# A change to a kernel

A Trainium2 kernel in raw Bass. Each change is traced through the code before it is run; then its result is given, and at the end why.

## The inputs

From the reference program:

~~~python
D_MODEL = 1024
BATCH = 1
SEQ = 1024
DEPTH = 1
CTX_LEN = 256
GRID_W = 64
MIX_WIDTH = D_MODEL
HY_WIDTH = MIX_WIDTH // 2
HG_WIDTH = MIX_WIDTH - HY_WIDTH
HG_HEADS = 4
HG_HEAD_DIM = HG_WIDTH // HG_HEADS
HY_ORDER = 2
HY_SHORT = 3
HY_BANDS = 16
HY_POS_DIM = 2 * HY_BANDS + 1
HY_FILTER_HIDDEN = 64
HY_DECAY_TARGET = 1e-2
HY_FAST_DECAY = 0.3
HY_SLOW_DECAY = 1.5
HY_WINDOW_SHIFT = 0.05
CHUNK = 64
N_EXPERTS = 16
CAPACITY_FACTOR = 2
EXPERT_FF = 2 * D_MODEL
IN_COLS = 3 * HY_WIDTH + 5 * HG_WIDTH
EPS = 1e-6
DEPTH_2 = 2
MIX_W = D_MODEL
FOURIER_W = MIX_W // 4
FOURIER_GROUPS = 4
FOURIER_GD = FOURIER_W // FOURIER_GROUPS
POOL_W = MIX_W // 4
POOL_WINDOWS = (2, 4, 8, 16)
POOL_GD = POOL_W // len(POOL_WINDOWS)
ATTN_W = MIX_W - FOURIER_W - POOL_W
QK_DIM = 64
V_DIM = 2 * QK_DIM
N_HEADS = ATTN_W // V_DIM
QK_W = N_HEADS * 2 * QK_DIM
Q_BLOCK = 128
ROPE_THETA = 10000.0
A_OFF = 0
B_OFF = A_OFF + FOURIER_W
Q_OFF = B_OFF + POOL_W
K_OFF = Q_OFF + QK_W
def setup_inputs(seed=0):
    out = dict(first_inputs(seed))
    for name, value in second_inputs(seed + 1).items():
        if name != "x":
            out[name + "_2"] = value
    return out
def setup_inputs(seed=0):
    import zlib
    import numpy as np
    out = dict(_drawn_inputs(seed))
    spreads = {}
    factors = {'ctx': 8.0,
     'c_ctx': 8.0,
     'hy_conv_b': 5.138,
     'hy_pos_b1': 3.801,
     'hy_freq1': 8.0,
     'hy_pos_b2': 3.218,
     'hy_freq2': 8.0,
     'hy_norm_g': 5.101,
     'hg_lb': 5.534,
     'hg_norm_g': 7.145,
     'norm2_g': 4.88,
     'ctx_2': 2.706,
     'norm_g_2': 4.217,
     'qk_norm_g_2': 8.0,
     'lam_vecs_2': 8.0,
     'subln_g_2': 7.177}
    for name, (base, spread) in spreads.items():
        noise = np.random.default_rng([zlib.crc32(name.encode()), seed]).standard_normal(out[name].shape)
        drawn = base * np.exp(spread * noise) if base else spread * noise
        out[name] = jnp.asarray(drawn.astype(out[name].dtype))
    for name, factor in factors.items():
        out[name] = (out[name] * factor).astype(out[name].dtype)
    return out
~~~

## The kernel

This version passes the check below. Parts that the changes do not touch are left out, as marked.

~~~python
import math
from contextlib import ExitStack, contextmanager
import concourse.bass as bass
import numpy as np
from concourse import mybir
F32 = mybir.dt.float32
F32R = mybir.dt.float32r
BF16 = mybir.dt.bfloat16
U32 = mybir.dt.uint32
ALU = mybir.AluOpType
ACT = mybir.ActivationFunctionType
AX = mybir.AxisListType.X
P = 128
D = 1024
KD = D // P
SEQ = 1024
NT = SEQ // P
CTX = 256
NC_ = CTX // P
TOK = SEQ + CTX
BANK = 512
GRID = 64
# ... lines 23 to 26 left out
HFF = 64
POS = 33
E = 16
CAP = 128
# ... lines 31 to 44 left out
        self.sem, self.n = sem, 0
# ... lines 46 to 51 left out
        self.sem, self.base = sem, 0
    def at(self, k):
        return self.base + 16 * k
    def close(self, k):
        self.base += 16 * k
class Core:
    def __init__(self, nc, io, tap):
        self.nc, self.io, self.tap = nc, io, tap
# ... lines 60 to 64 left out
        self.load = [Lane(self.sem(f"load_done_{i}")) for i in range(12)]
        self.store = [Lane(self.sem(f"store_done_{i}")) for i in range(8)]
        self.hstore = [Lane(self.sem(f"store_done_hw_{i}")) for i in range(8)]
    def sem(self, name):
        return self.stack.enter_context(self.nc.semaphore(name))
# ... lines 70 to 77 left out
class Stage:
    def __init__(self, core, name):
        self.core, self.nc, self.name = core, core.nc, name
        self.stack = ExitStack()
    def __enter__(self):
        return self
    def __exit__(self, *a):
        self.stack.close()
    def sb(self, name, shape, dt=F32):
        return self.stack.enter_context(self.nc.sbuf_tensor(f"{self.name}_{name}", shape, dt))
    def banks(self, n, dt=F32):
        return [self.stack.enter_context(self.nc.psum_tensor(f"{self.name}_bank{i}", [P, BANK], dt))
                for i in range(n)]
    def sem(self, name):
        core = self.core
        s = core.zeroed_sems.pop() if core.zeroed_sems else core.sem(f"stage_{core.n_stage_sems}_{self.name}_{name}")
        core.n_stage_sems += 1
        core.used_sems.append(s)
        return s
    def dma_sem(self, name):
        return self.core.sem(f"{self.name}_{name}")
    @contextmanager
    def block(self):
        core = self.core
        mine, core.used_sems = core.used_sems, []
        with self.nc.Block() as block:
            retired, core.retired_sems = core.retired_sems, mine
            if retired:
                @block.gpsimd
                def _(pool):
                    for s in retired:
                        pool.sem_clear(s)
            yield block
        core.zeroed_sems += retired
# ... lines 112 to 115 left out
class Parts:
    def __init__(self, st, name, shape):
        self.high, self.low = st.sb(name + "_high", shape, F32R), st.sb(name + "_low", shape, F32R)
    def __getitem__(self, key):
        return self.high[key], self.low[key]
def product(nc, out, lhs, rhs, start, stop):
    nc.tensor.matmul(out, lhs[0], rhs[0], start=start, stop=False)
    nc.tensor.matmul(out, lhs[0], rhs[1], start=False, stop=False)
    return nc.tensor.matmul(out, lhs[1], rhs[0], start=False, stop=stop)
def offsets(vec):
    at, n = {}, 0
    for name, k in vec:
        at[name] = n
# ... lines 129 to 131 left out
AT_A, N_A = offsets(VEC_A)
AT_B, N_B = offsets(VEC_B)
def vector_columns(arrays):
    cols = np.zeros((P, N_A + N_B + 4), np.float32)
    at = 0
# ... lines 137 to 143 left out
        self.core, self.nc, self.x, self.junk, self.lanes = core, core.nc, x, junk, lanes
# ... lines 145 to 149 left out
        self.core.act(act, self.nc.scalar.activation(self.junk, self.x[t], ACT.Square, accum_out=self.ss[:, t:t + 1]))
# ... lines 151 to 157 left out
    nc, io = core.nc, core.io
# ... lines 159 to 164 left out
        raw = [st.sb(f"raw{i}", [P, KD, BANK]) for i in range(RING)]
# ... lines 166 to 168 left out
        rows = [st.sb(f"rows{i}", [2, BANK]) for i in range(len(groups))]
        bias = st.sb("bias", [2, nc_])
        bank = st.banks(8)
        vecs, ident, silu_done, mods_done = (st.sem(x) for x in ("vecs", "ident", "silu", "mods"))
        lb_less, w_used, bias_added = (st.sem(x) for x in ("lb_less", "w_used", "bias_added"))
        high, low = st.sem("high"), st.sem("low")
        halves = [slice(0, KD // 2), slice(KD // 2, KD)]
# ... lines 176 to 183 left out
            def _(sp):
                sp.dma_start(core.cols[:, :], io["vectors"]).then_inc(vecs, 16)
                for i, k0, k1, lane in pieces:
                    name, l, g = groups[i]
                    sp.dma_start(raw[i][:, k0:k1, :],
                                 io[name][l, k0 * P:k1 * P, g * BANK:(g + 1) * BANK].rearrange("(k p) n -> p k n", p=P)
                                 ).then_inc(lane.sem, 16)
                    if (i, k1) == (0, KD):
                        sp.dma_start(core.ident[:, :], io["t_ident"]).then_inc(ident, 16)
                        sp.dma_start(bias[:, :], io["ada_b"][0][0:nc_].partition_broadcast(2)).then_inc(biases, 16)
                for i in range(2):
                    ahead_x(sp, i)
                ahead_w(sp)
            @block.gpsimd
            def _(pool):
                nc.gpsimd.memset(core.eps[:, :], EPS).then_inc(eps_set, 1)
# ... lines 200 to 294 left out
        self.core, self.nc = core, core.nc
        self.jobs = [("col", g) for g in self.COLS] + [("row", g) for g in self.ROWS] + [("late", i) for i in range(LATE_EARLY)]
        self.N, self.NC, self.NR = len(self.jobs), len(self.COLS), len(self.ROWS)
        self.raw = [st.sb(f"vec{i}", [P, KD // 2, BANK]) for i in range(self.SLOTS)]
        self.pick = st.sb("pick", [P, 5])
        self.acc = [[t[:, v * BANK:(v + 1) * BANK] for v in range(2)] for t in whole]
        self.rows = [junk[0:2, r * BANK:(r + 1) * BANK] for r in range(2)]
# ... lines 302 to 313 left out
        j, half = divmod(h, 2)
# ... lines 315 to 323 left out
        for to, g in self.bias_of:
# ... lines 325 to 327 left out
        kind, _ = self.jobs[j]
# ... lines 329 to 350 left out
        kind, _ = self.jobs[j]
# ... lines 352 to 372 left out
        core, c0 = self.core, 4 * self.COLS[0]
# ... lines 374 to 408 left out
    def close(self):
        for r in range(2):
            self.kept[r].close((self.N - self.NC) // 2)
# ... lines 412 to 414 left out
        self.core, self.nc = core, core.nc
        self.N = len(LATE) - LATE_MID
        self.raw = [t.rearrange("p (k n) -> p k n", n=BANK) for t in x]
        self.acc = [[t[:, v * BANK:(v + 1) * BANK] for v in range(2)] for t in whole]
        self.rows = [t[0:2, 0:BANK] for t in spent]
        self.bank = banks
        self.high, self.low = ([t[:, 4 * v:4 * v + 4, :].rearrange("p h t -> p (h t)") for v in range(2)] for t in staged)
# ... lines 422 to 424 left out
        self.picks, self.used, self.summed, self.highs, self.lows, self.finished, self.copied = (
            st.sem("next_" + k) for k in ("picks", "used", "summed", "highs", "lows", "finished", "copied"))
# ... lines 427 to 468 left out
    def finish(self, pe, j):
        if j == 0:
            pe.wait_ge(self.picks, 1)
        if j >= 2:
            pe.wait_ge(self.copied, j - 1)
        to = self.bank[j % 2][0:2, :]
        for v in range(2):
            pick = self.pick_r[:, 2 * v:2 * v + 2]
            pe.wait_ge(self.lows, 2 * j + v + 1)
            self.nc.tensor.matmul(to, pick, self.high[v], start=v == 0, stop=False)
            last = self.nc.tensor.matmul(to, pick, self.low[v], start=False, stop=v == 1)
        last.then_inc(self.finished, 1)
# ... lines 481 to 496 left out
        self.core, self.nc = core, core.nc
# ... lines 498 to 502 left out
        io = self.core.io
# ... lines 504 to 535 left out
class LateMods:
    RING, ROWS, N = 2, 2, LATE_MID
    def __init__(self, core, st, rows):
        self.core, self.nc = core, core.nc
        self.raw = [st.sb(f"raw{i}", [P, KD, BANK]) for i in range(self.RING)]
        self.rows = rows
        self.bank = st.banks(2)
        self.done, self.copied = (core.sem(f"late_{k}") for k in ("product", "rows_copied"))
# ... lines 544 to 570 left out
    def close(self):
        for r in range(self.RING):
            self.lane[r].close(len(range(r, self.N - LATE_EARLY, self.RING)))
        for r in range(self.ROWS):
            self.kept[r].close(len(range(r, self.N - LATE_EARLY, self.ROWS)))
def stage_front(core, name, segs, order, groups, rope=None, space=None, late=None, given=None, follow=False, mod=None,
                ahead=None, filter_inputs=None, vectors=False):
    nc, io = core.nc, core.io
# ... lines 579 to 585 left out
    N, G = len(jobs), len(groups)
    first, final = {}, {}
    for i, (g, _) in enumerate(jobs):
# ... lines 589 to 597 left out
    units, u = [], 0
# ... lines 599 to 602 left out
    RX, RS, NB, KP = 4, 6, 4, 4
# ... lines 604 to 627 left out
        bank = st.banks(8)
        (rms_done, xn_done, turned, out_a, out_v, split, done, copied_a, copied_v, high, low, w_free) = (
            st.sem(k) for k in ("rms", "xn", "turned", "out_a", "out_v", "split", "product", "copied_a", "copied_v",
                                "high", "low", "w_free"))
# ... lines 632 to 656 left out
        following = None
# ... lines 658 to 685 left out
                def load_x(t):
                    if t >= RX:
                        sp.wait_ge(turned, 2 * (t - RX) + 2)
                    if t == FIRST:
                        sp.wait_ge(core.scattered, 16 * E)
                    sp.dma_start(x[t % RX][:, :], tiles[t][0]).then_inc(x_lane(t)[0].sem, 16)
# ... lines 692 to 1162 left out
        self.raw = [rest[:, i * SEQ:(i + 1) * SEQ] for i in range(HY_RAW)]
# ... lines 1164 to 1173 left out
    raw, lane = hyena_raw(core, i)
# ... lines 1175 to 1177 left out
    nc, raw = core.nc, hyena_raw(core, i)[0]
# ... lines 1179 to 1184 left out
    half = SEQ // 2
    add, sub = core.hyena_start.fold[n % 2]
# ... lines 1187 to 1191 left out
def stage_filter(core, name="filter"):
    nc, io = core.nc, core.io
    HF = NT // 2
    CH = HY // P
    RS = 6
    ORDER = (4, 5, 6, 7, 2, 3, 0, 1)
    units = [(o, g, s) for o in range(2) for g in range(2) for s in ((0, 1) if o or g else (1, 0))]
# ... lines 1199 to 1215 left out
        whole, first = [st.sb(f"abs{i}", [P, 2, HY]) for i in range(2)], [wave_high[:, i * HY:(i + 1) * HY].bitcast(F32) for i in range(2)]
        acc = [st.sb(f"acc{o}", [P, HY]) for o in range(2)]
        odd = [[st.sb(f"odd{i}{j}", [P, HY]) for j in range(2)] for i in range(3)]
        half = [st.sb(f"even_odd{i}", [P, HY]) for i in range(2)]
# ... lines 1220 to 1223 left out
        bank = st.banks(8)
# ... lines 1225 to 1229 left out
        core.hyena_start = start = HyenaStart(core)
# ... lines 1231 to 1406 left out
                def sums(u):
                    o, g, s = units[u]
                    pool.wait_ge(paired, pairs(where[u, 2] + 1))
                    pool.wait_ge(copied, copies(where[u, 0] + 1))
                    e, x = total[u % 2][:, :], odd[u % 3][0][:, :]
                    for m in range(2):
                        n = 4 * u + m
                        if n >= RS:
                            pool.wait_ge(core.hstore[n % RS].sem, core.hstore[n % RS].at(n // RS))
                        a, b = (e, x) if s == 0 else (x, e)
                        nc.gpsimd.tensor_tensor(out[n % RS][:, :], a, b, ALU.subtract if m else ALU.add).then_inc(final_sum, 1)
# ... lines 1418 to 1474 left out
                def sums(u):
                    o, g, s = units[u]
                    eo, x = half[u % 2][:, :], odd[u % 3][1][:, :]
                    dve.wait_ge(copied, copies(where[u, 1] + 1))
                    for m in range(2):
                        n = 4 * u + 2 + m
                        if n >= RS:
                            dve.wait_ge(core.hstore[n % RS].sem, core.hstore[n % RS].at(n // RS))
                        a, b = (eo, x) if s == 0 else (x, eo)
                        nc.vector.tensor_tensor(out[n % RS][:, :], a, b, ALU.subtract if m else ALU.add).then_inc(final_dif, 1)
# ... lines 1485 to 1533 left out
        self.gate = flat(0, 3 * TOK)
# ... lines 1535 to 1542 left out
    for to, s in ((r0, d), (c, 1 - d)):
        last = core.nc.scalar.activation(view(to, s, [[2, TOK // 2]]), view(z, s, [[2, TOK // 2]]), ACT.Sigmoid, scale=-1.0)
# ... lines 1545 to 1548 left out
    for to, s in ((r0, d), (c, 1 - d)):
# ... lines 1550 to 1555 left out
    pairs, gates = [[2, SEQ // 2], [1, 2]], [[2, SEQ // 2], [TOK + 1, 2]]
# ... lines 1557 to 1560 left out
def stage_hyena(core, name="hyena"):
    nc, io = core.nc, core.io
    CH, TH = HY // P, SEQ // 2
    HB, FT, UN = BANK // 2, TH // P, 2 * TH // P
    RAW, RSP = 3, 2
    HELPED = range(CH + 2, 3 * CH)
    with Stage(core, name) as st:
# ... lines 1568 to 1572 left out
        at = [0]
        def take(n):
            at[0] += n
            return forward[:, at[0] - n:at[0]]
# ... lines 1577 to 1588 left out
        bank = st.banks(8)
# ... lines 1590 to 1617 left out
        with st.block() as block:
            @block.sync
            def _(sp):
# ... lines 1621 to 1623 left out
                for i in range(HY_EARLY + 1, 3 * CH):
                    if i in tables:
                        src, dst, loaded = tables[i]
# ... lines 1627 to 1638 left out
            def _(pool):
                for o in range(2):
# ... lines 1641 to 1651 left out
                    for f in range(FT):
                        F, Q = o * FT + f, o * (FT - 1) + f
# ... lines 1654 to 1900 left out
            def _(dve):
# ... lines 1902 to 1923 left out
                def sum_products(o, f):
                    n, F = UN * o + 2 * f, o * FT + f
# ... lines 1926 to 1938 left out
                def difference_products(o, f):
                    n, F = UN * o + 2 * f + 1, o * FT + f
# ... lines 1941 to 1970 left out
                def finish(n):
# ... lines 1972 to 2042 left out
def stage_hgrn(core, name="hgrn"):
    nc, io = core.nc, core.io
    H, TL, UT = HG_HEADS, NT + NC_, NT // 2
    ORDER = [[NT + c for c in range(NC_)] + list(range(NT)), [NT + c for c in reversed(range(NC_))] + list(reversed(range(NT)))]
# ... lines 2047 to 2055 left out
        core.out_raw = out_st.sb("raw", [P, 4, BANK])[:, :, :]
        core.out_y = tuple(out_st.sb(k, [P, 4, P], F32R)[:, :, :] for k in ("y_high", "y_low"))
        core.out_split = split_high[:, :, :], out_st.sb("split_low", [P, 4, BANK], F32R)[:, :, :]
    with Stage(core, name) as st:
        v = st.sb("v", [P, TL, BANK])
        mask = st.sb("mask", [P, LEVELS, P])
        S = [[st.sb(f"s{d}{i}", [P, NT, P]) for d in range(2)] for i in range(2)]
        A = [st.sb(f"a{i}", [P, NT, P]) for i in range(3)]
# ... lines 2064 to 2072 left out
        core.out_w = st.sb("out_w", [P, 4, BANK])
        q_, ksum = [head.q, q1[:, :]], [head.ksum, ksum1[:, :]]
        gate, s0, ob = head.gate, head.s0, head.ob
        out_o, out_g = head.out_o.rearrange("p (h c) -> p h c", c=P), head.out_g
        core.out_first = out_o, out_g
        core.out_hyena = head.out_hyena.rearrange("p (k t) -> p k t", t=P)
        core.out_early, core.out_piece = st.dma_sem("out_early"), st.dma_sem("out_piece")
        bank = st.banks(8)
# ... lines 2081 to 2114 left out
        with st.block() as block:
# ... lines 2116 to 2156 left out
            def _(pool):
                for h in range(H):
                    for j in range(FINE):
                        pool.wait_ge(placed, LEVELS * h + j + 1)
                        pool.wait_ge(behind, LEVELS * h + j + 1)
                        behind_product(nc.gpsimd, h, j, 1).then_inc(behind_q, 1)
                pool.wait_ge(y_high, 1)
                nc.gpsimd.tensor_tensor(core.out_y[1], core.out_hyena, core.out_y[0].bitcast(F32), ALU.subtract).then_inc(y_low, 1)
                pool.wait_ge(y_low, 1)
            @block.scalar
            def _(act):
# ... lines 2168 to 2177 left out
                def gates(h, d):
# ... lines 2179 to 2418 left out
            def _(dve):
# ... lines 2420 to 2464 left out
                def carry_state(h, k):
# ... lines 2466 to 2469 left out
                    for j, s in enumerate(batch(k)):
# ... lines 2471 to 2473 left out
                        if i == 0:
                            ins = nc.vector.tensor_copy(to, new)
                        else:
                            was = s0 if i == 1 else S[h % 2][d][:, ORDER[d][i], :]
                            ins = nc.vector.scalar_tensor_tensor(to, was, decay(d, ORDER[d][i]), new, ALU.mult, ALU.add)
# ... lines 2479 to 2502 left out
def stage_mix_norm(core, raw, yo, hT, logits, name="mixout"):
    nc, io = core.nc, core.io
    H = HG_HEADS
    WP = 4
    RY, RX = 3, 4
    with Stage(core, name) as st:
# ... lines 2509 to 2516 left out
        gate, rw = st.sb("gate", [P, D]), st.sb("rw", [P, KD, E])
        st.sb("gap0", [P, 304])
        piece = lambda k: st.sb(k, [P, 4, BANK], F32R)
        w1_high, _, w1_low = piece("w1_high"), piece("split_high"), piece("w1_low")
        st.sb("rows", [P, 2 * BANK])
# ... lines 2522 to 2527 left out
        bank = st.banks(7)
        routing, routed, hyena_rest = st.sem("routing"), st.sem("routed"), st.sem("hyena_rest")
        hyena, gain, rooted, silu, gated, turned, placed, done, added, w_high, w_low, y_high, y_low = (
# ... lines 2531 to 2789 left out
def stage_router(core, scores, raw, late, first, name="router"):
    nc, io = core.nc, core.io
    ROUNDS, HT, RH, TURN = CAP // 8, NT // 2, 4, 12
    with Stage(core, name) as st:
# ... lines 2794 to 2799 left out
        second, top, least = st.sb("second", [CAP, E]), st.sb("top", [E, CAP]), st.sb("least", [E, 1])
# ... lines 2801 to 2805 left out
        bank = st.banks(4)
# ... lines 2807 to 2815 left out
        with st.block() as block:
            @block.sync
            def _(sp):
                sp.dma_start(iota[:, :], io["t_iota"][:, 0:P]).then_inc(inputs, 16)
                sp.dma_start(tokid[:, :, :], io["t_tokid"].rearrange("p (t v) -> p t v", v=2)).then_inc(inputs, 16)
                for i in range(NL):
                    late.load(sp, i)
                    if i >= late.RING:
                        late.store(sp, i - late.RING)
                for n in range(len(raw)):
                    for s in range(2):
                        load_half(core, sp, raw, n, s)
                for i in range(NL - late.RING, NL):
                    late.store(sp, i)
            @block.gpsimd
            def _(pool):
# ... lines 2832 to 2839 left out
                left = aff
                for v in range(3):
                    core.pool(pool, nc.gpsimd.tensor_copy(tv[:, :, :, 2 + v], left[:, :, :]))
                    if v < 2:
                        core.pool(pool, nc.gpsimd.tensor_tensor(rest[v][:, :, :], left[:, :, :], tv[:, :, :, 2 + v], ALU.subtract))
                        left = rest[v]
# ... lines 2846 to 2919 left out
            def _(dve):
# ... lines 2921 to 2934 left out
                left = affinity
                for r in range(ROUNDS):
                    eight = lists[:, 8 * r:8 * r + 8]
                    if r < ROUNDS - 1:
                        step(nc.vector.max(eight, left))
                        step(nc.vector.match_replace(work[:, :], eight, left, -1.0))
                        left = work[:, :]
# ... lines 2942 to 2985 left out
def stage_moe(core, raw, yo, first, late, follow, following_x, name="moe"):
    nc, io = core.nc, core.io
# ... lines 2988 to 2992 left out
        bank = st.banks(8)
# ... lines 2994 to 2996 left out
        high, low, xplaced = first.high, first.low, first.xplaced
# ... lines 2998 to 3002 left out
        core.last_scatter = last_scatter
# ... lines 3004 to 3011 left out
            def _(sp):
                sp.dma_start(g2, core.mod_rows[0][0, 5 * D:6 * D].partition_broadcast(P)).then_inc(gain, 16)
                for n in range(RW, E * UNITS):
                    for s in range(2):
                        sp.wait_ge(low, 2 * (n - RW) + s + 1)
                        load_half(core, sp, raw, n, s)
                late.wait_stores(sp)
                for j, load in enumerate(follow):
                    sp.wait_ge(low, 2 * (E * UNITS - RW + j + 1))
                    load(sp)
# ... lines 3022 to 3220 left out
def load_first_head(core, sp):
    for m in range(2):
        for dst, src in zip(core.head_parts, (core.q_parts, core.k_high, core.k_low)):
            sp.dma_start(dst[:, m, :].bitcast(F32), src[m, :, :]).then_inc(core.load[2 + m].sem, 16)
    sp.dma_start(core.head_v[:, :, :], core.v_tok[:, 0:P].rearrange("(t p) c -> p t c", p=P)).then_inc(core.load[0].sem, 16)
def stage_attend(core, l, tiles_q, y_att, ahead, name):
    nc, io = core.nc, core.io
    TL = NT + NC_
    items = [(h, t) for h in range(HEADS2) for t in range(NT)]
    N = len(items)
# ... lines 3231 to 3234 left out
    X = len(rider)
# ... lines 3236 to 3244 left out
    with Stage(core, name) as st:
# ... lines 3246 to 3253 left out
        sums, rinv = st.sb("sums", [P, N + X, 2]), st.sb("rinv", [P, N + X, 2])
# ... lines 3255 to 3260 left out
        with st.block() as block:
            @block.sync
            def _(sp):
                def load_head(h):
                    if h >= 2:
                        sp.wait_ge(scored, 2 * (h - 1) * nq)
                    for m in range(2):
                        lane = core.load[2 + 2 * (h % 2) + m]
                        for dst, src in ((q_parts, core.q_parts), (k_high, core.k_high), (k_low, core.k_low)):
                            sp.dma_start(dst[h % 2][:, m, :].bitcast(F32), src[2 * h + m, :, :]).then_inc(lane.sem, 16)
                core.stored(sp, core.hstore[0:8])
                sp.dma_start(lv, io["lam_vecs_2"][l].partition_broadcast(P)).then_inc(vectors, 16)
                for h in range(HEADS2):
# ... lines 3274 to 3280 left out
                    if h == 1:
                        for dst, src, lane in ahead:
                            sp.dma_start(dst, src).then_inc(core.load[lane].sem, 16)
# ... lines 3284 to 3379 left out
            def _(pool):
                pool.wait_ge(lam, 1)
                for i in range(N):
                    pool.wait_ge(inverted, i + 1)
                    for j, c0, c1 in spans(i):
                        b = p[i % (LAG + 1)][1][:, c0:c1]
                        last = nc.gpsimd.tensor_scalar(b, b, rinv[:, j, 1:2], neg_lam[:, :], ALU.mult, ALU.mult)
                    last.then_inc(scaled, 1)
# ... lines 3388 to 3440 left out
def load_out_weights(core, sp, l, raw, p, to=None):
    half, part = divmod(p, 2)
    sp.dma_start(raw[p], core.io["w_out_2"][l][part * BANK:(part + 1) * BANK, half * BANK:(half + 1) * BANK].rearrange(
        "(k p) n -> p k n", p=P)).then_inc(to or core.load[3 + p % 2].sem, 16)
PADL, PADR = 16, 8
def stage_mix2(core, l, segs, a, tab, first_u, y_att, y_mix, raw, name):
    nc, io = core.nc, core.io
    TL = sum(n for _, n in segs)
    W = TL * P
    RQ = 4
    with Stage(core, name) as st:
        eo = [st.sb(f"eo{i}", [P, 2, QUARTER]) for i in range(2)]
        tabc = [st.sb(f"tabc{i}", [P, NC_, CTX]) for i in range(2)]
        F = [[st.sb(f"f{cs}{c}", [P, W]) for c in range(2)] for cs in range(2)]
# ... lines 3455 to 3457 left out
        gate = [st.sb(f"gate{i}", [P, W]) for i in range(3)]
        u = [st.sb(f"u{i}", [P, PADL + nt * P + PADR]) if i else first_u for i, (_, nt) in enumerate(s for s in segs for j in range(2))]
        s1, s2 = st.sb("s1", [P, PADL + SEQ + PADR]), st.sb("s2", [P, PADL + SEQ + PADR])
# ... lines 3461 to 3477 left out
        cols = [(c, min(BANK, W - c)) for c in range(0, W, BANK)]
# ... lines 3479 to 3481 left out
        gates = [4, 5, 6, 7, 0, 1, 2, 3]
# ... lines 3483 to 3486 left out
        with st.block() as block:
            @block.sync
            def _(sp):
# ... lines 3490 to 3506 left out
                for pos in range(2):
                    k = gates[pos]
                    sp.dma_start(gate[pos][:, :], core.gate_t[k * P:(k + 1) * P, 0:W]).then_inc(core.load[pos].sem, 16)
                for pos in range(2, KD):
                    k = gates[pos]
                    if pos >= 3:
                        was = pos - 3
                        sp.wait_ge(normed if was < 4 else placed, (was % 4 + 1) * len(cols))
# ... lines 3515 to 3541 left out
            def _(pe):
                def sums(m):
                    hd, (c0, n) = m // len(cols), cols[m % len(cols)]
                    if m == 0:
                        pe.wait_ge(ones_set, 1)
                    pe.wait_ge(squared, m + 1)
                    for j in range(n // P):
                        col = hd * TL + c0 // P + j
                        last = nc.tensor.matmul(bank[6][:, col:col + 1], square[m % RQ][:, j * P:(j + 1) * P], ones[:, 0:1],
                                                start=True, stop=True)
                    last.then_inc(summed, 1)
# ... lines 3553 to 3606 left out
            def _(act):
# ... lines 3608 to 3611 left out
                def squares(m):
# ... lines 3613 to 3615 left out
                    nc.scalar.activation(square[m % RQ][:, 0:n], y_att[:, hd, c0:c0 + n], ACT.Square).then_inc(squared, 1)
# ... lines 3617 to 3646 left out
            def _(dve):
# ... lines 3648 to 3661 left out
                for i, (j, t0, nt) in enumerate(seg_u):
# ... lines 3663 to 3674 left out
                    def take(rows, src, ahead, w):
                        return nc.vector.scalar_tensor_tensor(pooled[j][rows, t0 * P:t0 * P + n],
                                                              src[rows, PADL + ahead:PADL + ahead + n], 1.0 / w,
                                                              u[i][rows, PADL:PADL + n], ALU.mult, ALU.subtract)
# ... lines 3679 to 3694 left out
                    take(spans[1][0], s2, spans[1][2] // 2 - 1, spans[1][2]).then_inc(pool_done, 1)
# ... lines 3696 to 3716 left out
def stage_out2(core, l, halves, raw, space, rows, following, following_x, name):
# ... lines 3718 to 3720 left out
    RY = 3
    with Stage(core, name) as st:
# ... lines 3723 to 3725 left out
        gate, x, out = parts[0:2], parts[2:5], parts[5:8]
        gate_bias = st.sb("gate_bias", [P, D])
# ... lines 3728 to 3735 left out
        gates, done, scaled, added, w_high, w_low, y_high, y_low = (st.sem(k) for k in (
            "gates", "product", "scaled", "added", "w_high", "w_low", "y_high", "y_low"))
        with st.block() as block:
            @block.sync
            def _(sp):
                load_out_weights(core, sp, l, w_raw, 2, third_loaded)
                sp.wait_ge(w_low, 5)
                load_out_weights(core, sp, l, w_raw, 3)
                for v in range(2):
                    sp.dma_start(gate[v][:, :], core.mod_rows[1 + l][v, 2 * D:3 * D].partition_broadcast(P)
                                 ).then_inc(gates, 16)
                sp.dma_start(gate_bias[:, :], io["b_mod_2"][l, 2 * D:3 * D].partition_broadcast(P)).then_inc(gates, 16)
                for t, (src, _, _) in enumerate(rows):
                    if t >= 3:
                        sp.wait_ge(added, 2 * (t - 2))
                    sp.dma_start(x[t % 3][:, :], src).then_inc(core.load[t % 3].sem, 16)
                    if t == 3:
                        sp.wait_ge(w_low, 2 * WP + 2)
                    following(sp, t)
# ... lines 3755 to 3761 left out
            def _(act):
                def high(t):
                    if t >= RY:
                        act.wait_ge(done, 2 * (t - RY + 1))
# ... lines 3766 to 3788 left out
            def _(pe):
                for n in range(2 * n_tiles):
                    t, half = divmod(n, 2)
                    if n >= 8:
                        pe.wait_ge(scaled, n - 7)
                    for k in range(KD):
                        if k % 4 == 0:
                            pe.wait_ge(y_low, 2 * t + k // 4 + 1)
                        if n == 0 and k < 4:
                            pe.wait_ge(w_low, k + 1)
                        elif n < 2 and k % 2 == 0:
                            pe.wait_ge(w_low, 4 * n + k // 2 + 3)
                        last = product(nc, bank[n % 8][:, :], y[t % RY][:, k, :], w[:, k, half * BANK:(half + 1) * BANK],
                                       k == 0, k == KD - 1)
                    last.then_inc(done, 1)
            @block.vector
            def _(dve):
                for i, (p, s) in enumerate(pieces):
# ... lines 3807 to 3809 left out
                dve.wait_ge(gates, 48)
                for v in range(2):
                    core.dve(dve, nc.vector.tensor_tensor(gate[v], gate[v], gate_bias[:, :], ALU.add))
                for n in range(2 * n_tiles):
                    t, half = divmod(n, 2)
                    c = slice(half * BANK, (half + 1) * BANK)
# ... lines 3816 to 3818 left out
                    dve.wait_ge(done, n + 1)
# ... lines 3820 to 3822 left out
                    nc.vector.tensor_tensor(out[t % 3][:, c], bank[n % 8][:, :], gate[rows[t][2]][:, c],
                                            ALU.mult).then_inc(scaled, 1)
                    dve.wait_ge(scaled, n + 1)
                    nc.vector.tensor_tensor(out[t % 3][:, c], out[t % 3][:, c], x[t % 3][:, c], ALU.add).then_inc(added, 1)
            @block.gpsimd
            def _(pool):
                def low(t):
                    for j in range(2):
                        pool.wait_ge(y_high, 2 * t + j + 1)
                        c = slice(4 * j, 4 * j + 4)
                        nc.gpsimd.tensor_tensor(y[t % RY].low[:, c, :], halves[j][:, :, t * P:(t + 1) * P],
                                                y[t % RY].high[:, c, :].bitcast(F32), ALU.subtract).then_inc(y_low, 1)
                low(0)
                for t, (_, dst, _) in enumerate(rows):
                    if t + 1 < n_tiles:
                        low(t + 1)
                    pool.wait_ge(added, 2 * t + 2)
                    pool.dma_start(dst, out[t % 3][:, :]).then_inc(core.store[t % 3].sem, 16)
                for j in range(3):
                    pool.wait_ge(core.store[j].sem, core.store[j].at(len(range(j, n_tiles, 3))))
        for j in range(2):
            core.load[3 + j].close(1 + j)
# ... lines 3845 to 3850 stand in the diff
        core.ident = core.keep("ident", [P, P])
        core.cols = core.keep("cols", [P, N_A + N_B + 4])
        core.col_a, core.col_b = core.cols[:, 0:N_A], core.cols[:, N_A:N_A + N_B]
        core.col_c = core.cols[0:HFF, N_A + N_B:N_A + N_B + 4]
        core.lb = core.keep("lb", [P, 2, 8])
        core.mod1 = core.keep("mod1", [P, 48, 2])
        core.mod2 = [core.keep(f"mod2_{l}", [P, 24, 2]) for l in range(2)]
        core.sc = [core.keep(f"sc{i}", [P, 8]) for i in range(7)]
        core.eps, core.silu = core.keep("eps", [P, 1]), core.keep("silu", [P, 32])
        core.head0 = core.keep("head0", [P, 2, HG_HEADS])
# ... lines 3861 to 3863 left out
        core.mod_rows = [core.dram("mod_rows1", [2, 48 * P]), core.dram("mod_rows2", [2, 24 * P]),
# ... lines 3865 to 3868 left out
def run_first(core, out):
    io = core.io
    core.hy_wave = core.dram("hy_wave", [HFF, SEQ])
    with Stage(core, "first") as st:
        raw, x = st.sb("raw", [P, KD, BANK]), [st.sb(f"x{i}", [P, D]) for i in range(4)]
# ... lines 3874 to 3880 left out
def run_first_projection(core, given):
# ... lines 3882 to 3885 left out
    def filter_inputs(sp):
        for r in range(2):
            rows = slice(r * HFF, (r + 1) * HFF)
            sp.dma_start(wave[rows, :], core.hy_wave).then_inc(core.load[8].sem, 16)
# ... lines 3890 to 3892 left out
        for o in range(2):
            sp.dma_start(core.filter_in[3][o], io["hy_bias"][0][o].partition_broadcast(P)).then_inc(core.load[10].sem, 16)
# ... lines 3895 to 3935 left out
def run_moe(core, out):
# ... lines 3937 to 3945 left out
    with Stage(core, "moe_w") as sw:
        raw = [core.z[:, ZN - KD * BANK:ZN], core.z[:, 0:KD * BANK], sw.sb("raw2", [P, KD * BANK])]
        yo = [sw.sb(f"yo{i}", [P, D]) for i in range(2)]
        space = FrontSpace(raw, yo, core.z[:, KD * BANK:ZN - KD * BANK])
# ... lines 3950 to 3953 left out
        def context(sp):
            for t in range(NC_):
                sp.dma_start(space.x[t], core.io["ctx_2"][0][t * P:(t + 1) * P, :]).then_inc(core.load[t].sem, 16)
# ... lines 3957 to 3971 left out
ZN = (NT + NC_) * BANK + KD * BANK
# ... lines 3973 to 3986 left out
def load_mod_rows(core, sp, l, to):
    row, bias = to
    sp.dma_start(row, core.mod_rows[1 + l].rearrange("v (c p) -> (v c) p", p=P)).then_inc(core.load[10].sem, 16)
# ... lines 3990 to 3992 left out
def run_second_front(core, l, space=None, given=None, ahead=None, mod=None):
# ... lines 3994 to 4021 left out
    stage_front(core, name + "_front", segs, order, groups, rope=io["qk_norm_g_2"][l], space=space, late=l, given=given, follow=True,
                mod=mod or space.mod, ahead=ahead)
def run_second(core, out, l):
# ... lines 4025 to 4027 left out
    if l:
        tile, mod = core.next_x
        run_second_front(core, l, given=(front_raw, [core.z[:, i * D:(i + 1) * D] for i in range(4)]), ahead=tile, mod=mod)
# ... lines 4031 to 4033 left out
    TL = NT + nctx
    with Stage(core, name + "_y") as sy:
        y_att = sy.sb("y_att", [P, 4, TL * P])
        a = sy.sb("a", [P, TL, 256])
        first_u = sy.sb("first_u", [P, PADL + SEQ + PADR])
        space = sy.sb("space", [P, 8 * D])
        tab = [space[:, 2 * i * D:2 * (i + 1) * D].rearrange("p (t k) -> p t k", k=QUARTER) for i in range(2)]
# ... lines 4041 to 4044 left out
        ahead += [(tab[i][:, :, :], io[k].rearrange("(t p) k -> p t k", p=P), 7 + i) for i, k in enumerate(("t_tok_cos", "t_tok_sin"))]
        ahead.append((first_u[:, PADL:PADL + SEQ], core.b_t[0:P, 0:SEQ], 9))
        stage_attend(core, l, list(tiles), y_att, ahead, name + "_att")
        y_mix = core.z[:, 0:4 * TL * P].rearrange("p (c t) -> p c t", c=4)
        raw = [front_raw[:, 4 * i:4 * i + 4, :] for i in range(2)]
        stage_mix2(core, l, [(0, NT)] + ([(NT, NC_)] if nctx else []), a, tab, first_u, y_att, y_mix, raw, name + "_mix")
        dst = (core.x3, core.ctx3) if l == 0 else (out[0], None)
        if l == 0:
            next_tiles = [a[:, 4 * t:4 * t + 4, :].rearrange("p t c -> p (t c)") for t in range(2)]
            core.next_x = next_tiles, [a[0:48, 8, i * P:(i + 1) * P] for i in range(2)]
        def following(sp, t):
            if l == 0 and t == 3:
                load_mod_rows(core, sp, 1, core.next_x[1])
                for p in range(4):
                    load_front_weights(core, sp, front_raw, io["w_in_2"][1][:, 3 * BANK:4 * BANK], p)
            if l == 0 and t == 6:
                for i in range(2):
                    sp.wait_ge(core.store[i].sem, core.store[i].at(1))
# ... lines 4063 to 4069 stand in the diff
def tables():
    f64 = np.float64
    t = {}
    t["t_ident"] = np.eye(P)
    t["t_iota"] = np.tile(np.arange(SEQ), (P, 1))
    tok = np.arange(SEQ).reshape(NT, P).T
    t["t_tokid"] = np.stack([tok // P * P, tok % P], axis=2).reshape(P, 2 * NT)
    f32 = np.float32
    pos = np.linspace(0.0, 1.0, SEQ, dtype=f32)[:, None]
    w = (f32(2.0 * math.pi) * np.arange(SEQ, dtype=f32)[:, None] / f32(SEQ)).astype(f32)
# ... lines 4080 to 4111 left out
    rows, cols = np.arange(SEQ) // GRID, np.arange(SEQ) % GRID
# ... lines 4113 to 4151 left out
~~~

## The check

Each version is built for the chip and then run in the instruction-level simulator with its race detector on. The run must end, and the outputs must be finite and agree with the reference within bounds. A version can fail by a data race, a semaphore race, a deadlock, NaN or inf, wrong values, a read of memory that it has not written, or a refusal by the build. The simulator fills memory that was never written with NaN and refuses most reads of bytes that still belong to an earlier tile. The race detector takes semaphore waits and drains, with what follows from them, as order. Queue order serves between TensorE's matmuls and transposes, except in the row-tile case below; on another engine it does not order a compute instruction's write after an earlier compute instruction's read, whatever the distance. It also counts as data races, when nothing orders them, two engines on one PSUM bank and 32-partition quadrant, reads included; two matmuls from different row tiles of one tiling mode into one bank and quadrant; and two Pool instructions in which different Q7 cores both read or both write the same 16 partitions, the cores being counted from each operand's start partition. A wait on an engine's compute instruction covers its earlier compute instructions. Most reads of SBUF or PSUM bytes last written under another tensor's name are refused, padding included.

## Change 1, to the kernel above

~~~diff
--- before.py
+++ after.py
@@ -3845,6 +3845,187 @@
         for j in range(3):
             core.load[j].close(len(range(j, n_tiles, 3)))
             core.store[j].close(len(range(j, n_tiles, 3)))
+def stage_last_out(core, l, halves, raw, space, x_in, dst, name):
+    nc, io = core.nc, core.io
+    HT, F, RX = NT // 2, 7, 4
+    units = [(t, 0) for t in range(HT)] + [(HT + t, 1) for t in range(HT)] + [(t, 1) for t in range(HT)] + [(HT + t, 0) for t in range(HT)]
+    with Stage(core, name) as st:
+        A, B = ([Parts(st, f"{k}{i}", [P, 4, BANK]) for i in range(2)] for k in ("a", "b"))
+        s1, t1 = st.sb("s1", [P, 4, BANK]), st.sb("t1", [P, 4, BANK])
+        b12, b22 = st.sb("b12", [P, 4, BANK]), st.sb("b22", [P, 4, BANK])
+        gate, gate_bias = st.sb("gate", [P, D]), st.sb("gate_bias", [P, D])
+        quarter = [space[:, i * 4 * BANK:(i + 1) * 4 * BANK].rearrange("p (t n) -> p t n", n=BANK) for i in range(4)]
+        x, out, first, second = quarter
+        b11, b21 = raw[0][:, :, :], raw[1][:, :, :]
+        (a11, a21), (a12, a22) = ([h[:, :, i * HT * P:(i + 1) * HT * P] for i in range(2)] for h in halves)
+        lefts = [a11, a12, a11, a21, s1[:, :, :], a12, a22]
+        rights = [b11, b21, b11, b12[:, :, :], t1[:, :, :], b22[:, :, :], b21]
+        bank = st.banks(8)
+        b12_loaded, b22_loaded = st.dma_sem("b12_loaded"), st.dma_sem("b22_loaded")
+        a_high, b_high, a_low, b_low, done, taken, first_copied, t_made, s_made, s1_made, gated, gates, added = (st.sem(k) for k in (
+            "a_high", "b_high", "a_low", "b_low", "product", "taken", "first_copied", "t_made", "s_made", "s1_made", "gated",
+            "gates", "added"))
+        x_lane, out_lane = core.load[5:5 + RX], core.hstore[0:RX]
+        def sums(f, j):
+            return bank[HT * (f % 2) + j][:, :]
+        def cols(half):
+            return slice(half * BANK, (half + 1) * BANK)
+        with st.block() as block:
+            @block.sync
+            def _(sp):
+                def load_x(u):
+                    t, half = units[u]
+                    sp.dma_start(x[:, u % RX, :], x_in[t * P:(t + 1) * P, cols(half)]).then_inc(x_lane[u % RX].sem, 16)
+                load_out_weights(core, sp, l, [None, None, b12[:, :, :]], 2, b12_loaded)
+                load_out_weights(core, sp, l, [None, None, None, b22[:, :, :]], 3, b22_loaded)
+                sp.dma_start(gate[:, :], core.mod_rows[1 + l][0, 2 * D:3 * D].partition_broadcast(P)).then_inc(gates, 16)
+                sp.dma_start(gate_bias[:, :], io["b_mod_2"][l, 2 * D:3 * D].partition_broadcast(P)).then_inc(gates, 16)
+                for u in range(RX):
+                    load_x(u)
+                for u, (t, half) in enumerate(units):
+                    sp.wait_ge(added, u + 1)
+                    sp.dma_start(dst[t * P:(t + 1) * P, cols(half)], out[:, u % RX, :]).then_inc(out_lane[u % RX].sem, 16)
+                    if u + RX < len(units):
+                        load_x(u + RX)
+                for i in range(RX):
+                    sp.wait_ge(out_lane[i].sem, out_lane[i].at(len(units) // RX))
+            @block.tensor
+            def _(pe):
+                for f in range(F):
+                    for j in range(HT):
+                        if f == 2:
+                            pe.wait_ge(first_copied, j + 1)
+                        if f >= 3:
+                            pe.wait_ge(taken, HT * (f - 3) + j + 1)
+                        for k in range(4):
+                            if j == 0:
+                                pe.wait_ge(b_low, 4 * f + k + 1)
+                                pe.wait_ge(a_low, 4 * f + k + 1)
+                            last = product(nc, sums(f, j), A[f % 2][:, k, j * P:(j + 1) * P], B[f % 2][:, k, :],
+                                           k == 0, k == 3)
+                        last.then_inc(done, 1)
+            @block.scalar
+            def _(act):
+                def highs(f):
+                    if f == 0:
+                        act.wait_ge(core.load[3].sem, core.load[3].at(1))
+                    if f == 1:
+                        act.wait_ge(core.load[4].sem, core.load[4].at(1))
+                    if f >= 2:
+                        act.wait_ge(done, HT * (f - 1))
+                        act.wait_ge(t_made, (2, 3, 1, 2, 4)[f - 2])
+                    for k in range(4):
+                        nc.scalar.activation(B[f % 2].high[:, k, :], rights[f][:, k, :], ACT.Copy).then_inc(b_high, 1)
+                        if k == 0 and f == 4:
+                            act.wait_ge(s1_made, 1)
+                        if k == 0 and f in (2, 3, 5):
+                            act.wait_ge(s_made, {2: 2, 3: 1, 5: 3}[f])
+                        nc.scalar.activation(A[f % 2].high[:, k, :], lefts[f][:, k, :], ACT.Copy).then_inc(a_high, 1)
+                highs(0)
+                highs(1)
+                for j in range(HT):
+                    act.wait_ge(done, j + 1)
+                    nc.scalar.activation(first[:, j, :], sums(0, j), ACT.Copy).then_inc(first_copied, 1)
+                for f in range(2, F):
+                    highs(f)
+            @block.gpsimd
+            def _(pool):
+                def lows(f):
+                    if f == 1:
+                        pool.wait_ge(a_low, 4)
+                    for k in range(4):
+                        pool.wait_ge(a_high, 4 * f + k + 1)
+                        nc.gpsimd.tensor_tensor(A[f % 2].low[:, k, :], lefts[f][:, k, :], A[f % 2].high[:, k, :].bitcast(F32),
+                                                ALU.subtract).then_inc(a_low, 1)
+                def add_x(v):
+                    for u in range(4 * v, 4 * v + 4):
+                        pool.wait_ge(gated, u + 1)
+                        pool.wait_ge(x_lane[u % RX].sem, x_lane[u % RX].at(u // RX + 1))
+                        nc.gpsimd.tensor_tensor(out[:, u % RX, :], out[:, u % RX, :], x[:, u % RX, :], ALU.add).then_inc(added, 1)
+                nc.gpsimd.tensor_tensor(s1[:, :, :], a21, a22, ALU.add).then_inc(s1_made, 1)
+                lows(1)
+                lows(2)
+                lows(3)
+                add_x(0)
+                lows(4)
+                lows(5)
+                add_x(1)
+                lows(6)
+            @block.vector
+            def _(dve):
+                step = lambda ins: core.dve(dve, ins)
+                def b_lows(f, left=False):
+                    for k in range(4):
+                        dve.wait_ge(b_high, 4 * f + k + 1)
+                        nc.vector.tensor_tensor(B[f % 2].low[:, k, :], rights[f][:, k, :], B[f % 2].high[:, k, :].bitcast(F32),
+                                                ALU.subtract).then_inc(b_low, 1)
+                        if left:
+                            dve.wait_ge(a_high, 4 * f + k + 1)
+                            nc.vector.tensor_tensor(A[f % 2].low[:, k, :], lefts[f][:, k, :], A[f % 2].high[:, k, :].bitcast(F32),
+                                                    ALU.subtract).then_inc(a_low, 1)
+                def take(f, to, other):
+                    for j in range(HT):
+                        dve.wait_ge(done, HT * f + j + 1)
+                        dve.wait_ge(first_copied, HT)
+                        nc.vector.tensor_tensor(to[:, j, :], other[:, j, :], sums(f, j), ALU.add).then_inc(taken, 1)
+                def finish(f, v, other):
+                    for j in range(HT):
+                        u = 4 * v + j
+                        dve.wait_ge(done, HT * f + j + 1)
+                        if v:
+                            dve.wait_ge(out_lane[u % RX].sem, out_lane[u % RX].at(u // RX))
+                        g = gate[:, cols(units[u][1])]
+                        dve.wait_ge(first_copied, HT)
+                        ins = nc.vector.tensor_tensor(out[:, u % RX, :], other[:, j, :], sums(f, j), ALU.add)
+                        if f == 4:
+                            step(ins)
+                            ins = nc.vector.tensor_tensor(second[:, j, :], second[:, j, :], sums(f, j), ALU.add)
+                        ins.then_inc(taken, 1)
+                        dve.wait_ge(taken, HT * (f - 1) + j + 1)
+                        ins = nc.vector.tensor_tensor(out[:, u % RX, :], out[:, u % RX, :], g, ALU.mult)
+                        if v < 2:
+                            ins.then_inc(gated, 1)
+                        else:
+                            step(ins)
+                            dve.wait_ge(x_lane[u % RX].sem, x_lane[u % RX].at(u // RX + 1))
+                            nc.vector.tensor_tensor(out[:, u % RX, :], out[:, u % RX, :], x[:, u % RX, :], ALU.add).then_inc(added, 1)
+                b_lows(0, True)
+                b_lows(1)
+                dve.wait_ge(b12_loaded, 16)
+                nc.vector.tensor_tensor(t1[:, :, :], b12[:, :, :], b11, ALU.subtract).then_inc(t_made, 1)
+                dve.wait_ge(t_made, 1)
+                dve.wait_ge(b22_loaded, 16)
+                nc.vector.tensor_tensor(b11, b22[:, :, :], t1[:, :, :], ALU.subtract).then_inc(t_made, 1)
+                dve.wait_ge(s1_made, 1)
+                nc.vector.tensor_tensor(a21, a11, a21, ALU.subtract).then_inc(s_made, 1)
+                dve.wait_ge(s_made, 1)
+                nc.vector.tensor_tensor(a11, s1[:, :, :], a11, ALU.subtract).then_inc(s_made, 1)
+                dve.wait_ge(gates, 32)
+                step(nc.vector.tensor_tensor(gate[:, :], gate[:, :], gate_bias[:, :], ALU.add))
+                b_lows(2)
+                finish(1, 0, first)
+                dve.wait_ge(t_made, 2)
+                nc.vector.tensor_tensor(b12[:, :, :], b22[:, :, :], b12[:, :, :], ALU.subtract).then_inc(t_made, 1)
+                b_lows(3)
+                take(2, second, first)
+                dve.wait_ge(a_low, 8)
+                dve.wait_ge(s_made, 2)
+                nc.vector.tensor_tensor(a12, a12, a11, ALU.subtract).then_inc(s_made, 1)
+                dve.wait_ge(t_made, 3)
+                nc.vector.tensor_tensor(b21, b21, b11, ALU.subtract).then_inc(t_made, 1)
+                b_lows(4)
+                take(3, first, second)
+                b_lows(5)
+                finish(4, 1, first)
+                b_lows(6)
+                dve.wait_ge(added, 8)
+                finish(5, 2, second)
+                finish(6, 3, first)
+        for j in range(2):
+            core.load[3 + j].close(1)
+        for i in range(RX):
+            x_lane[i].close(len(units) // RX)
+            out_lane[i].close(len(units) // RX)
 def build_program(nc, io, out, tap=None, upto=99):
     core = Core(nc, io, tap)
     with core.stack:
@@ -4063,7 +4244,10 @@
                     sp.dma_start(next_tiles[i], core.x3[i * P:(i + 1) * P, :]).then_inc(core.load[8 + i].sem, 16)
         rows = [(x[t * P:(t + 1) * P, :], dst[0][t * P:(t + 1) * P, :], 0) for t in range(NT)]
         rows += [(ctx[t * P:(t + 1) * P, :], dst[1][t * P:(t + 1) * P, :], 1) for t in range(nctx)]
-        stage_out2(core, l, (y_mix, y_att), raw, space, rows, following, core.next_x[0] if l == 0 else None, name + "_out")
+        if l:
+            stage_last_out(core, l, (y_mix, y_att), raw, space, x, out[0], name + "_out")
+        else:
+            stage_out2(core, l, (y_mix, y_att), raw, space, rows, following, core.next_x[0], name + "_out")
 STAGES = [("first", run_first), ("filter", run_filter), ("hyena", run_hyena),
           ("hgrn", run_hgrn), ("moe", run_moe),
           ("layer0", lambda core, out: run_second(core, out, 0)), ("layer1", lambda core, out: run_second(core, out, 1))]
~~~

### Trace

1. The diff, in order.
   - New `stage_last_out`: 7 products `f`, 16 `units`; tiles `A`, `B`, `s1`, `t1`, `b12`, `b22`, `gate`, `gate_bias`; `space` cut into `x, out, first, second`; in-place edits of `raw` and of the halves; 8 banks, with product f in banks 4*(f%2)+j.
   - Semaphores: 13 stage semaphores, 2 DMA semaphores, lanes load[3..8] and hstore[0..3].
   - `sync` block: loads of b12, b22, gates and x; one store per unit.
   - `tensor` block: F*HT product groups.
   - `scalar` block: high parts, and copies of product 0 into `first`.
   - `gpsimd` block: s1, low parts of A, `add_x`.
   - `vector` block: low parts of B, the sums, `take`, `finish`.
   - Caller: layer 1 now calls `stage_last_out`; layer 0 keeps `stage_out2`.

2. Algebra. p=0..3 gives b11, b21, b12, b22. The left edits make a21 = a11-a21, a11 = s1-a11, a12 = a12-a11; the right edits make t1 = b12-b11, b11 = b22-t1, b12 = b22-b12, b21 = b21-b11. The products are M1 = a11·b11, M2 = a12·b21, M6, M7, M5, M3 and minus M4. Units 0..3 get M1+M2, units 4..7 get M1+M6+M7+M5, units 8..11 get M1+M6+M5+M3, units 12..15 get M1+M6+M7-M4. These are the Winograd forms for rows and columns (t,0), (HT+t,1), (t,1), (HT+t,0). The values are right if the order holds.

3. Space. New tiles: A and B 65536 bytes per partition, four [P,4,512] tiles 32768, gate and bias 8192, in all 106496. `y_att` 16384, `a` 8192, `first_u` 4192, `space` 32768. `z` would be 36864 if it is ZN fp32 columns, and the line placing `front_raw` is left out. An exact total cannot be formed; nothing printed shows an overflow. `quarter` uses 4*2048 = 8192 columns, exactly `space`. Eight banks of 2 KiB fill PSUM exactly, and GpSimd touches none of them.

4. Do the operand buffers get overwritten early? For f=2, `act.wait_ge(done, HT * (f - 1))` waits for 4, so product 0 has finished with A[0] and B[0]; f=6 waits for 20, products 0..4. Low parts follow through `a_high` and `b_high`. `b11` is overwritten after `dve.wait_ge(t_made, 1)`, which covers Vector's earlier reads, and after b_high 4, which covers Scalar's. `a12` is overwritten after `a_low` 8, past the Pool reads of lows(1). These close.

5. Are the shared counters safe? `a_low` gets 4 from Vector, then Pool; Pool's `pool.wait_ge(a_low, 4)` in lows(1) orders the two. `added` gets 8 from Pool, then Vector after `dve.wait_ge(added, 8)`. `gates` has two DMAs and one wait for the full 32. The Trainium skill's DMA page says only the full count means the data has landed, and b12 and b22 each have their own semaphore. No race here.

6. PSUM reuse. f=2 waits `first_copied` j+1; f=3 waits `taken` j+1 (finish(1) read bank 4+j); f=4 waits 4+j+1 (take(2)); f=6 waits 12+j+1, posted by the second bank read in finish(4). No bank is rewritten under a reader.

7. Deadlock? finish(1) needs done 8, products 0 and 1 only. It comes before t_made 3, which highs(3) needs; take(2) needs done 12, where product 2 needs lows(2) and b_lows(2), both earlier. finish(4) for u=4 waits the store of u=0, which needs add_x(0), which precedes lows(4) on Pool. No cycle appears. `out_lane.at(1..3)` and the x lanes match four uses each, and `close(1)` on load[3] and load[4] matches one load each, p=0 and p=1.

8. Vector's reuse of `first` and `second`. take(2), for j=0, reads `first[:, 0, :]`, writes `second[:, 0, :]` and posts `taken` 5. Later take(3, first, second), j=0, runs `to[:, j, :], other[:, j, :], sums(f, j)`: it writes `first[:, 0, :]` and reads `second[:, 0, :]`. Does any wait put it after take(2)? The Vector waits in between are:
   - `a_low` 8, `s_made` 2 and `t_made` 3, all posted without take(2); Vector's own t_made 3 precedes take(2);
   - `b_high` 17..20 in b_lows(4): Scalar's highs(4) needs done 12, t_made 1 and s1_made, none of which includes take(2);
   - `done` 13 in take(3) itself, and `first_copied` 4, an old Scalar count.

9. Following done 13 back: product 3, j=0, waits `taken` 0+0+1 = 1, from finish(1). It also waits b_low 16, posted by b_lows(3) before take(2), and a_low 16, from Pool's lows(3), which hangs on highs(3): done 8, t_made 3, s_made 1. PE does not wait `taken` 5 until product 4. For the last trip, j=3, done 16 carries only `taken` 4. So nothing behind any of these waits reaches take(2). `take` has no wait on `taken`, and the waits of that kind stand only in `finish`.

10. Does instruction distance close it? Between take(2) and take(3) stand two large subtractions and four b_lows, but the check states that queue order outside TensorE does not order a write after an earlier read, whatever the distance. The Trainium skill's VectorE page says the per-op DRAIN is a start-to-start gap and not a data-visibility fence. The explicit `drain` that would count is absent, and `step` is not called in this span. The write of `first[:, j, :]` after the read is therefore unordered for every j.

11. The next place: finish(4) j=0 reads `first[:, 0, :]` written by take(3) (taken 9). Its waits are done 17, behind which product 4 waited `taken` 5, a_low 20 and b_low 20, the last from b_lows(4), which precedes take(3); the hstore lane for u=0; `first_copied` 4; and b_high 24, which brings done 16. None covers taken 9 before the first add; the `taken` wait comes after that add. It is a second unordered pair, and `second` in take(3) is a third. finish(5) follows the steps and `taken` waits of finish(4), so its reads of `second` are covered.

12. Weighing. The arithmetic, counters, banks and lanes hold. The pair take(2) reading and take(3) writing `first` has no semaphore path on any schedule, so the race detector should report it; values would most likely be right. The forecast is a data race in SBUF on the Vector engine.

Verdict before the run: it fails with a data race (chance of passing: 8 in 100).

### Result

The version failed with a data race.

~~~text
RaceCondition: Single-core race (core 0)
READ(layer1_y_space) without proper synchronization with prior op WRITE(layer1_y_space) which is DVE instruction #2796, but this READ is only synchronized with DVE instructions through #2795.
Prior Instruction I-33070 : DVE TensorTensor wait:S[stage_31_front1_vec_biased]>=4 out=[dt.float32@layer1_y_space_set+6144:[[8192, 128], [1, 512]]] in=[dt.float32@layer1_y_space_set+4096:[[8192, 128], [1, 512]], dt.float32@layer1_out_bank0_set:[[512, 128], [1, 512]]] op=AluOpType.add  update:S[stage_32_front1_vec_copied]++1
Current Instruction I-33095 : DVE TensorTensor wait:S[stage_31_front1_vec_biased]>=4 out=[dt.float32@layer1_y_space_set+4096:[[8192, 128], [1, 512]]] in=[dt.float32@layer1_y_space_set+6144:[[8192, 128], [1, 512]], dt.float32@layer1_out_bank4_set:[[512, 128], [1, 512]]] op=AluOpType.add  update:S[stage_32_front1_vec_copied]++1
~~~

## Trying a fix

Step 11 found it, as its third pair. I-33070 is `take(2)`, j=0, writing `second[:, 0, :]` at offset 6144 (#2796). I-33095 is `take(3)`, j=0, reading it, ordered only through #2795. Order is also needed for the pairs of steps 8 and 11 on `first`.

~~~diff
--- before.py
+++ after.py
@@ -3968,4 +3968,5 @@
                         dve.wait_ge(done, HT * f + j + 1)
                         dve.wait_ge(first_copied, HT)
+                        dve.wait_ge(taken, HT * (f - 2) + j + 1)
                         nc.vector.tensor_tensor(to[:, j, :], other[:, j, :], sums(f, j), ALU.add).then_inc(taken, 1)
                 def finish(f, v, other):
@@ -3975,4 +3976,5 @@
                         if v:
                             dve.wait_ge(out_lane[u % RX].sem, out_lane[u % RX].at(u // RX))
+                            dve.wait_ge(taken, HT * (f - 2) + j + 1)
                         g = gate[:, cols(units[u][1])]
                         dve.wait_ge(first_copied, HT)
~~~

`take(3)` now waits for `taken` 5+j, which covers both the write of `second` and the read of `first` in `take(2)`. `finish(4)` waits for 9+j, covering `take(3)`; products 5 and 6 get 13+j and 17+j. Every count is posted by earlier Vector instructions, so no deadlock arises, and no tile or semaphore is added. The remaining risk is a later fault, perhaps in lane bases set by left-out lines; a recount of the other pairs found none. Chance of passing: 88 in 100.

The patched version passed the check.

The run passes, so the two added waits together close the reported race; neither hunk was run alone, and the patched version was not run on a chip. The patch cures the fault. It gives up only Vector starting `take(3)` or `finish(4)` before the matching earlier write has completed. For products 2, 5 and 6 the new waits add no order, since earlier `taken` waits in `finish` already reached those counts.

## Why change 1 failed

The check's rule decides: Vector instructions are ordered only by waits or drains and what follows from them. The VectorE page of the Trainium skill agrees that the per-op DRAIN is no read-after-write fence. Before the change nothing was at risk here: `stage_out2` ran for both layers and passed no partial sums between two buffers.

On a chip, the skill page measured the stale read only between consecutive Vector operations and says one intervening operation removes it. Nine stand between these two, so only the checker likely objects (not run).

The trace in hindsight. The trace's forecast of a data race on Vector was right. Steps 8 and 9 decided it: no wait before `take(3)` reaches `take(2)`. They led with the overwrite of `first`; the message names the read of `second` in the same two instructions, which step 11 listed as a third pair.

Step 11's second pair, `finish(4)` reading `first`, is ordered in the patched version by `taken` 9+j; no run shows the detector reporting it. Step 3's space total rested on left-out lines; reaching the race shows that the build accepted it. Step 12's remark on values was a guess, and the failing version's values were never compared.

To carry over. When a change passes partial sums between two buffers on VectorE, trace for each read and overwrite whether some wait's chain reaches the increment of the earlier Vector instruction or of a Vector instruction after it, or whether a drain stands between; a wait on the matmul that feeds the later one may carry only older Vector counts.
